# A change to a kernel

A Trainium2 kernel in raw Bass. Each change is traced through the code before it is run; then its result is given, and at the end why.

## The inputs

From the reference program:

~~~python
D_MODEL = 1024
BATCH = 1
SEQ = 256
DEPTH = 2
N_MIXERS = 2
CONV_WIDTH = 3
HEAD_DIM = 64
N_Q_HEADS = D_MODEL // HEAD_DIM
N_KV_HEADS = 4
GROUP = N_Q_HEADS // N_KV_HEADS
WINDOW = 128
BLOCK = 128
D_FF = ((8 * D_MODEL // 3 + 255) // 256) * 256
QKV_WIDTH = (N_Q_HEADS + 2 * N_KV_HEADS) * HEAD_DIM
N_CONV_LAYERS = (DEPTH + 1) // 2
N_ATTN_LAYERS = DEPTH // 2
EPS = 1e-6
DEPTH_2 = 1
N_HEADS = 8
HEAD_DIM_2 = D_MODEL // N_HEADS
ATTN_WIDTH = N_HEADS * HEAD_DIM_2
ROT_DIM = HEAD_DIM_2 // 4
ROPE_THETA = 500000.0
MOBA_BLOCK = 256
MOBA_TOPK = 3
Q_CHUNK = 32
LRU_WIDTH = D_MODEL
LRU_BLOCKS = 4
LRU_BLOCK_WIDTH = LRU_WIDTH // LRU_BLOCKS
CONV_WIDTH_2 = 4
LRU_C = 8.0
D_FF_2 = 4 * D_MODEL
NORM_EPS = 1e-6
MASK_VALUE = -1e30
SPLITS = (ATTN_WIDTH, 2 * ATTN_WIDTH, 3 * ATTN_WIDTH,
          3 * ATTN_WIDTH + LRU_WIDTH, 3 * ATTN_WIDTH + 2 * LRU_WIDTH,
          3 * ATTN_WIDTH + 2 * LRU_WIDTH + D_MODEL)
IN_COLS = 3 * ATTN_WIDTH + 2 * LRU_WIDTH + 2 * D_MODEL
def setup_inputs(seed=0):
    out = dict(first_inputs(seed))
    for name, value in second_inputs(seed + 1).items():
        if name != "x":
            out[name + "_2"] = value
    return out
def setup_inputs(seed=0):
    import zlib
    import numpy as np
    out = dict(_drawn_inputs(seed))
    spreads = {}
    factors = {'attn_q_gain': 5.0,
     'attn_k_gain': 4.958,
     'attn_sinks': 27.234,
     'conv_b_2': 3.382,
     'b_rg_a_2': 58.897,
     'b_rg_i_2': 33.669,
     'mlp_post_norm_2': 2.728}
    for name, (base, spread) in spreads.items():
        noise = np.random.default_rng([zlib.crc32(name.encode()), seed]).standard_normal(out[name].shape)
        drawn = base * np.exp(spread * noise) if base else spread * noise
        out[name] = jnp.asarray(drawn.astype(out[name].dtype))
    for name, factor in factors.items():
        out[name] = (out[name] * factor).astype(out[name].dtype)
    return out
~~~

## The kernel

This version passes the check below. Parts that the changes do not touch are left out, as marked.

~~~python
from contextlib import ExitStack
import concourse.bass as bass
from concourse import mybir
import numpy as np
F32 = mybir.dt.float32
F32R = mybir.dt.float32r
ACT = mybir.ActivationFunctionType
ALU = mybir.AluOpType
AX = mybir.AxisListType
P = 128
TOK = 256
D = 1024
KT = D // P
WARMING = 9
EPS = 1e-6
# ... lines 16 to 21 left out
ROWS = 48
PIECE = 8 * P
BIG = 1e30
BODIES = [("bx", 4), ("c", 2), ("o", 2), ("up0", 11), ("dn0", 6),
          ("qkv", 3), ("wo", 2), ("up1", 11), ("dn1", 6),
# ... lines 27 to 33 stand in the diff
for _name, _n in BODIES:
    B0[_name], T0[_name] = _b, _t
# ... lines 36 to 41 stand in the diff
for _name in ("bx", "up0", "dn0", "up1", "dn1", "mup", "mdn"):
    S0[_name] = _s
    _s += KT if _name in ("dn0", "dn1", "mdn") else TILES[_name]
def blocks_of(n):
    for name in ("dn0", "dn1"):
        first = 4 * B0[name]
        if first <= n < first + 24:
            return GROUP_K[(n - first) // 2 % 3][1]
    return 8
def chunk_offset(c):
    short = 0
    for name in ("dn0", "dn1"):
        first = 2 * B0[name]
        short += sum(1 for j in range(4) if first + 3 * j + 2 < c)
    return c * 2 * P * PIECE - short * 2 * P * 2 * P
# ... lines 57 to 65 left out
CON = {"ones": 0, "half": 128, "ident": 256, "mask": 384, "cos": 768, "sin": 1024}
# ... lines 67 to 71 left out
def build(nc, bias_in_dram, x_in, stream, vecs_in, sinks_in, cons_in, out):
    with ExitStack() as ctx:
        sb = lambda n, s, d=F32: ctx.enter_context(nc.sbuf_tensor(n, s, d))
        sem = lambda n: ctx.enter_context(nc.semaphore(n))
        raw = sb("raw", [P, 4, 2 * PIECE])
        whi = sb("whi", [P, 4, 8, P], F32R)
        wlo = sb("wlo", [P, 4, 8, P], F32R)
        x = sb("x", [P, KT, TOK])
        xa = sb("xa", [P, KT, 2, TOK], F32R)
# ... lines 81 to 85 left out
        sq = sb("sq", [P, 2, TOK])
        ssum = sb("ssum", [P, TOK])
        lnms = sb("lnms", [P, TOK])
        rbc = sb("rbc", [P, TOK])
        vecs = sb("vecs", [P, NVEC])
        cons = sb("cons", [P, NCON])
        sinks = sb("sinks", [P, 4 * PAIRS1])
        nsinks = sb("nsinks", [P, 4 * PAIRS1])
        kgain = sb("kgain", [P, 1])
        lamb = sb("lamb", [P, 6, KT])
        lam8 = sb("lam8", [P, KT])
        nlam8 = sb("nlam8", [P, KT])
        rtmp = sb("rtmp", [ROWS, 2, TOK])
        rcos = sb("rcos", [P, TOK])
# ... lines 100 to 105 stand in the diff
        esink = sb("esink", [P, 2, 4])
        rden = sb("rden", [P, 2, 4])
        region = ExitStack()
        hid = region.enter_context(nc.sbuf_tensor("hid", [P, 32, 2, TOK], F32R))
        mres = region.enter_context(nc.sbuf_tensor("mres", [P, KT, TOK], F32))
# ... lines 111 to 116 left out
        sb1 = lambda n, s: region1.enter_context(nc.sbuf_tensor(n, s, F32))
# ... lines 118 to 125 left out
        rq = sb1("rq", [P, 32])
        sb1("unused1", [P, 22 * 2 * TOK - (12 + 2 + 2 + 2) * TOK - 2 * 2 * 2 * 384 - 2 * 384 - 64])
        bias = sb1("bias", [P, HEADS1, 3 * P])
        region1.close()
        region2 = ExitStack()
# ... lines 131 to 137 stand in the diff
        rr = sb2("rr", [P, KT, TOK])
        g2 = sb2("g2", [P, KT, TOK])
        ga = sb2("ga", [P, KT, TOK])
        gl = sb2("gl", [P, KT, TOK])
        sc2 = sb2("sc2", [P, 2, 3 * P])
        pr2 = sb2("pr2", [P, 2, 3 * P])
        pt2 = sb2("pt2", [P, 2, 3 * P])
        region2.close()
        mix = q2
        bank = [ctx.enter_context(nc.psum_tensor(f"bank{i}", [P, 512], F32)) for i in range(8)]
        STAT, ATT, OUT = 4, 5, 7
        HSUM = 3 * P
        con = lambda name, n, rows=P: cons[0:rows, CON[name]:CON[name] + n]
        vec = lambda name, i: vecs[:, VEC[name] + i:VEC[name] + i + 1]
        small_in = sem("small_in")
        vecs_loaded = sem("vecs_loaded")
# ... lines 154 to 159 stand in the diff
        spilled = sem("spilled")
        pre_added = sem("pre_added")
        scaled = sem("scaled")
        hval_ready = sem("hval_ready")
        relu_ready = sem("relu_ready")
        emptied = sem("emptied")
# ... lines 166 to 208 left out
        lam_step = sem("lam_step")
        lam_act = sem("lam_act")
        tables_ready = sem("tables_ready")
        rot_out = sem("rot_out")
# ... lines 213 to 220 stand in the diff
        xc_lo = sem("xc_lo")
        ix_ready = sem("ix_ready")
        a_ready = sem("a_ready")
        m_step = sem("m_step")
# ... lines 225 to 241 left out
        stored = sem("stored")
        SPLIT = {"mix0": 0, "cy": 8, "ffn0": 16, "hid0": 24, "mix1": 46, "ffn1": 54, "hid1": 62, "pre2": 84,
                 "mpre": 92, "hid2": 100}
        SCALED = {"bx": 0, "up0": 16, "up1": 38}
# ... lines 246 to 256 stand in the diff
            return bank[4 + 2 * (part % 2) + m // 2][:, m % 2 * TOK:(m % 2 + 1) * TOK]
        def q_bank(t):
            return bank[t if t < 4 else 2 + t % 2][:, 0:TOK]
        def conv_acc(t):
            return bank[ATT + t % 2][:, 0:TOK]
        def head_of(r):
            i, odd = divmod(r - HEAD_AT, 3)
# ... lines 264 to 273 left out
        def _(sp):
            sp.dma_start(vecs[:], vecs_in).then_inc(vecs_loaded, 16)
            sp.dma_start(x[:, 0:4, :], x_in[:, 0:4, :]).then_inc(x_loaded[0], 16)
            for p in range(4):
                at = chunk_offset(p // 2)
                src = stream[at:at + 2 * P * PIECE].rearrange("(p n) -> p n", p=P)
                half = slice(p % 2 * PIECE, (p % 2 + 1) * PIECE)
                sp.dma_start(raw[:, p // 2, half], src[:, half])\
                  .then_inc(first_raw[p // 2] if p % 2 == 0 else raw_loaded[p // 2], 16)
                if p == 1:
                    sp.dma_start(x[:, 4:8, :], x_in[:, 4:8, :]).then_inc(x_loaded[1], 16)
            def load(b, h, offset, size, waits):
                if waits:
                    if h == 1:
                        sp.wait_ge(lo_ready, 4 * b - 4)
                    sp.wait_ge(raw_loaded[h], 16 * b)
                    if h == 0:
                        sp.wait_ge(lo_ready, 4 * b - 6)
# ... lines 292 to 297 stand in the diff
                        load(first + i, h, chunk_offset(2 * first) + (2 * i + h) * 2 * P * PIECE, 2 * PIECE, True)
                repeat(sp, count, body)
            sp.dma_start(cons[:], cons_in).then_inc(small_in, 16)
            sp.dma_start(sinks[:], sinks_in).then_inc(small_in, 16)
            for h in range(2):
                sp.wait_ge(raw_loaded[h], 16)
                load(1, h, chunk_offset(2 + h), 2 * PIECE, False)
            loads(2, 5)
            sp.dma_start(bias[:].rearrange("p h k -> p (h k)"), bias_in_dram).then_inc(bias_in, 16)
            loads(7, B0["dn0"] - 7)
            for name, after in (("dn0", "qkv"), ("dn1", "x2")):
                for c in range(12):
# ... lines 310 to 316 stand in the diff
                else:
                    sp.wait_ge(final_pool, t - 5)
                sp.dma_start(out[:, t, :], x[:, t, :]).then_inc(stored, 16)
            sp.wait_ge(stored, 16 * KT)
        @block.tensor
        def _(pe):
            def blocks(slot, X, tiles, dst, first, last, at=0):
                narrow = dst[:, 0:TOK]
                for i0 in range(0, len(tiles), 2):
                    pair = [(i, tiles[i]) for i in range(i0, min(i0 + 2, len(tiles)))]
                    for i, k in pair:
                        if dst.shape[1] == 2 * TOK:
                            pe.matmul(dst, whi[:, slot, at + i, :], X[:, k, :, :], start=first and i == 0, stop=False)
                        else:
                            pe.matmul(narrow, whi[:, slot, at + i, :], X[:, k, 0, :], start=first and i == 0,
                                      stop=False)
                            pe.matmul(narrow, whi[:, slot, at + i, :], X[:, k, 1, :], start=False, stop=False)
                    for i, k in pair:
                        ins = pe.matmul(narrow, wlo[:, slot, at + i, :], X[:, k, 0, :],
                                        start=False, stop=last and i == len(tiles) - 1)
                return ins
            ring = bank[0:4]
            def acc(i, wide=False):
                return ring[i % 4][:, 0:2 * TOK if wide else TOK]
            def stat(norm):
                if norm == 0:
                    pe.wait_ge(small_in, 32)
                pe.wait_ge(sq_added, SQ0[norm + 1])
                ins = pe.matmul(bank[STAT][:, 0:TOK], con("ones", P), ssum[:], start=True, stop=norm not in LATE)
# ... lines 346 to 355 stand in the diff
                    if step == "norm":
                        if norm is not None:
                            stat(norm)
                        continue
                    a, b, p = step
                    n, tile = 4 * B0[name] + p, T0[name] + p
                    if a == 0:
                        pe.wait_ge(lo_ready, n + 1)
                        if tile >= 4:
                            pe.wait_ge(emptied, tile - 3)
                    for k in range(a, b):
# ... lines 367 to 369 left out
                        ins = blocks(p, X, [k], acc(p, name in S0), k == 0, k == KT - 1, at=k)
                    if b == KT:
                        ins.then_inc(piece_done, 1)
# ... lines 373 to 377 left out
            def rest(name, X):
                count = dict(BODIES)[name] - 1
                def body(i):
                    for p in range(4):
                        pe.wait_ge(lo_ready, 4 * (B0[name] + 1 + i) + p + 1)
                        pe.wait_ge(emptied, T0[name] + 4 * (1 + i) + p - 3)
                        blocks(p, X, range(8), acc(p, name in S0), True, True).then_inc(piece_done, 1)
                repeat(pe, count, body)
            def gated_down(name, split_at):
                for q in range(24):
                    g, c, m = q // 6, q // 2 % 3, q % 2
                    k0, kts = GROUP_K[c]
                    n, tile = 4 * B0[name] + q, T0[name] + 4 * g + m + (2 if c == 2 else 0)
                    pe.wait_ge(lo_ready, n + 1)
# ... lines 392 to 395 left out
                    if c != 1:
                        pe.wait_ge(emptied, tile - 3)
                    blocks(n % 4, hid, range(k0, k0 + kts), acc(tile, c < 2), c != 1, c >= 1)\
                        .then_inc(piece_done, 1)
# ... lines 400 to 404 left out
            def c_tiles():
                for i in range(8):
                    pe.wait_ge(lo_ready, 4 * B0["c"] + i + 1)
                    pe.wait_ge(emptied, T0["c"] + i - 3)
                    blocks(i % 4, xa, range(8), acc(i), True, True).then_inc(piece_done, 1)
# ... lines 410 to 415 left out
            def head_sums(t):
# ... lines 417 to 421 left out
                else:
# ... lines 423 to 425 left out
                    for tb in range(2):
                        at = HSUM + 2 * tb
                        ins = pe.matmul(bank[ATT][:, at:at + 2], sq[:, t % 2, tb * P:(tb + 1) * P],
                                        con("half", P)[:, 0:P:P // 2], start=True, stop=True)
                    ins.then_inc(head_stat, 1)
            def q_tile(t, half):
                if half == 0:
                    pe.wait_ge(lo_ready, 4 * B0["qkv"] + t + 1)
                    pe.wait_ge(emptied, T0["qkv"] + t - 1)
                ins = blocks(t % 4, xa, range(4 * half, 4 * half + 4), q_bank(t), half == 0, half == 1, at=4 * half)
                if half == 1:
                    ins.then_inc(piece_done, 1)
# ... lines 438 to 444 left out
            pe.wait_ge(emptied, T0["qkv"] + 4)
            for f in range(2):
                for tb in range(2):
                    ins = pe.transpose(bank[OUT][:, (2 * tb + f) * P:(2 * tb + f + 1) * P],
                                       qkv[:, 2 + f, tb * P:(tb + 1) * P], con("ident", P))
            ins.then_inc(v_turned, 1)
            head_sums(4)
            def scores1(i):
                if i >= 1:
                    pe.wait_ge(masked, i)
                pe.wait_ge(emptied, T0["qkv"] + 4 + i + 1)
                for cols, q_cols, k_cols in ((slice(0, P), slice(0, P), slice(0, P)),
                                             (slice(P, 3 * P), slice(P, 2 * P), slice(0, 2 * P))):
                    for h in range(2):
                        rows = slice(64 * h, 64 * h + 64)
                        ins = pe.matmul(bank[h][:, cols], qkv[rows, 4 + i, q_cols],
                                        qkv[rows, i // 4, k_cols], start=True, stop=True)
                ins.then_inc(scores, 1)
            def turn1(i):
# ... lines 464 to 466 left out
                for h in range(2):
                    for j in range(3):
                        ins = pe.transpose(bank[ATT + h][:, j * P:(j + 1) * P], pr1[:, i % 2, h, j * P:(j + 1) * P],
                                           con("ident", P))
                ins.then_inc(pt_turned, 1)
            def values1(i):
# ... lines 473 to 475 left out
                for h in range(2):
# ... lines 477 to 482 left out
                    ins = pe.matmul(o[:, P:2 * P], v[1], pt[:, 2 * P:3 * P], start=False, stop=True)
                ins.then_inc(att_out, 1)
            pe.wait_ge(k_ready, 2)
            pe.wait_ge(v_ready, 1)
            for s in range(PAIRS1 + 1):
# ... lines 488 to 491 left out
                if s == 6:
                    ring = bank[2:4] + bank[0:2]
                    pe.wait_ge(emptied, T0["qkv"] + 11)
# ... lines 495 to 506 left out
                if s == 6:
                    pe.wait_ge(emptied, T0["qkv"] + 12)
                    first_body("wo", xb, None, att_lo, 0, [(0, 4, 1)])
                if s == 8:
                    first_body("wo", xb, None, att_lo, 0, [(5, 6, p) for p in range(4)])
                if s >= 1:
                    values1(s - 1)
            first_body("wo", xb, None, att_lo, 0, [(6, 7, p) for p in range(4)] + [(7, 8, p) for p in range(4)])
            rest("wo", xb)
# ... lines 516 to 529 stand in the diff
                if i >= 2:
                    pe.wait_ge(masked, h - 1)
                else:
                    pe.wait_ge(rg_emptied, 16)
                b = bank[ATT + i % 2]
                pe.matmul(b[:, 0:P], q2[:, i, 0:P], k2[:, i, 0:P], start=True, stop=True)
                pe.matmul(b[:, P:3 * P], q2[:, i, P:2 * P], k2[:, i, :], start=True, stop=True)\
                  .then_inc(scores, 1)
            def turn2(i):
                h = PAIRS1 + i
                pe.wait_ge(probs, i + 1)
# ... lines 541 to 547 stand in the diff
                ins.then_inc(pt_turned, 1)
# ... lines 549 to 554 stand in the diff
                v = [vtok2[:, tb, i * HD2:(i + 1) * HD2] for tb in range(2)]
                pt = pt2[:, i % 2, :]
                pe.matmul(o[:, 0:P], v[0], pt[:, 0:P], start=True, stop=True)
# ... lines 558 to 565 stand in the diff
                    turn2(head_of(r - 4))
                if head_of(r - 5) is not None:
                    values2(head_of(r - 5))
            first_body("x2", xa, NORM["pre2"], split_lo, SPLIT["pre2"], STAIR)
            for r in range(4, AT["ba"]):
                n = R0 + r
                pe.wait_ge(lo_ready, n + 1)
                if AT["rg"] <= r < AT["v2"]:
                    part = r - AT["rg"]
                    if part < 2:
                        pe.wait_ge(xc_lo, 4 * part + 4)
                    if part == 0:
                        pe.wait_ge(rbc_ready, NORM["pre2"] + 1)
                        pe.wait_ge(taps, 3 * KT)
                    if part >= 2:
                        pe.wait_ge(rg_emptied, 4 * (part - 1))
                    for m in range(4):
# ... lines 583 to 595 stand in the diff
            rest("ba", xb)
            first_body("bl", xa, None, lru_lo, 0, STAIR)
            rest("bl", xa)
            first_body("out2", xb, None, mrg_lo, 0, STAIR)
            rest("out2", xb)
# ... lines 601 to 603 left out
            first_body("mup", xa, NORM["mpre"], split_lo, SPLIT["mpre"], ONE_BY_ONE)
            rest("mup", xa)
            for q in range(32):
                g, c, m = q // 8, q // 2 % 4, q % 2
                n, tile = 4 * B0["mdn"] + q, T0["mdn"] + 4 * g + m + (2 if c == 3 else 0)
                pe.wait_ge(lo_ready, n + 1)
                if q in (0, 6):
                    pe.wait_ge(split_lo, SPLIT["hid2"] + (24 if q == 0 else 32))
                if c in (0, 3):
                    pe.wait_ge(emptied, tile - 3)
                blocks(n % 4, hid, range(8 * c, 8 * c + 8), acc(tile, c < 3), c in (0, 3), c >= 2)\
                    .then_inc(piece_done, 1)
            stat(NORM["mpost"])
        @block.scalar
        def _(act):
            def round_weights(b, p, kts=8, free=True):
                if free:
                    if p % 2 == 0:
                        act.wait_ge(raw_loaded[p // 2], 16 * b + 16)
                    act.wait_ge(piece_done, 4 * b + p - 3)
                slot = (b % 2) * 2 + p // 2
# ... lines 625 to 632 stand in the diff
                act.wait_ge(piece_done, n + 1)
                act.activation(spill[:, slot, :], ring[slot][:, TOK:2 * TOK], ACT.Copy).then_inc(spilled, 1)
            def square(t, norm, src):
                if t >= 2:
                    act.wait_ge(sq_added, SQ0[norm] + max(1, t - 2))
                elif norm > 0 and t == 0:
                    act.wait_ge(sq_added, SQ0[norm])
                elif norm > 0:
                    act.wait_ge(stat_ready, norm)
                act.activation(sq[:, t % 2, :], src, ACT.Square).then_inc(squared, 1)
            def norm_tile(t, gain, norm):
                act.activation(xa[:, t, 0, :], x[:, t, :], ACT.Copy, scale=vec(gain, t)).then_inc(split_hi, 1)
                square(t, norm, x[:, t, :])
            LOGS = "natural_log_exp_and_others"
            def rms(norm):
                act.wait_ge(stat_ready, norm + 1)
                act.activation(lnms[:], bank[STAT][:, 0:TOK], ACT.Ln, scale=1.0 / D, bias=EPS).then_inc(ln_ready, 1)
                act.wait_ge(ln_ready, norm + 1)
                act.activation(rbc[:], lnms[:], ACT.Exp, scale=-0.5).then_inc(rbc_ready, 1)
            act.preload_act_table_set(LOGS)
            act.wait_ge(vecs_loaded, 16)
            def first_tiles(tiles):
                for t in tiles:
                    act.activation(xa[:, t, 0, :], x[:, t, :], ACT.Copy, scale=vec("mix0", t)).then_inc(split_hi, 1)
# ... lines 657 to 664 left out
            act.wait_ge(raw_loaded[0], 16)
# ... lines 666 to 672 left out
            act.wait_ge(raw_loaded[1], 16)
            round_weights(0, 3, free=False)
            first_squares(range(6, 8))
            def decay_constant(q):
                if q == 1:
                    act.wait_ge(lam_step, 2)
                    act.activation(lamb[:, 1, :], lamb[:, 0, :], ACT.Exp, scale=-1.0).then_inc(lam_act, 1)
                if q == 3:
                    act.wait_ge(lam_step, 3)
                    act.activation(lamb[:, 3, :], lamb[:, 2, :], ACT.Ln).then_inc(lam_act, 1)
            def first_tap(t):
                act.wait_ge(u_ready, t + 1)
                act.activation(cv[:, t, :], u[:, t, 0:TOK], ACT.Copy, scale=vec("conv", t)).then_inc(tap_ready, 1)
# ... lines 686 to 695 left out
            for t in range(8):
# ... lines 697 to 699 left out
                act.wait_ge(emptied, T0["c"] + t + 1)
                act.activation(xb[:, t, 0, :], z[:, t % 4, :], ACT.Copy).then_inc(split_hi, 1)
            def residual_part(name, gain, norm):
                act.preload_act_table_set(LOGS)
                for t in range(8):
                    next_weights(4 * B0[name] + t)
                    act.wait_ge(emptied, T0[name] + t + 1)
# ... lines 707 to 749 left out
            def head_rstd(i):
                cols = slice(4 * i, 4 * i + 4)
                act.wait_ge(head_stat, 3 + i)
                act.activation(lnq[:, cols], bank[ATT][:, HSUM:HSUM + 4], ACT.Ln, scale=1.0 / HD1,
                               bias=EPS).then_inc(head_ln, 1)
# ... lines 755 to 770 left out
            act.activation(vtok[:].rearrange("p a b -> p (a b)"), bank[OUT][:, :], ACT.Copy).then_inc(v_ready, 1)
            head_rstd(0)
            def exps1(i):
# ... lines 774 to 777 left out
                for b in range(2):
                    cols = slice(0, P) if b == 0 else slice(P, 3 * P)
# ... lines 780 to 783 left out
                act.activation(esink[:, s, :], mx[:, s, :], ACT.Exp).then_inc(exped, 1)
            def copy_turned1(i):
# ... lines 786 to 788 left out
                for h in range(2):
                    ins = act.activation(pt1[:, h, :], bank[ATT + h][:, 0:3 * P], ACT.Copy)
                ins.then_inc(pt_ready, 1)
            def copy_out1(i):
# ... lines 793 to 798 left out
                act.activation(xb[:, i, 0, :], z[:, i % 2, :], ACT.Copy).then_inc(att_hi, 1)
# ... lines 800 to 811 left out
            ring = bank[2:4] + bank[0:2]
# ... lines 813 to 821 left out
            def copy_turned(i, pt):
# ... lines 823 to 826 left out
                act.activation(pt[:, i % 2, :], bank[STAT][:, 0:3 * P], ACT.Copy).then_inc(pt_ready, 1)
# ... lines 828 to 830 left out
            def beside(r):
                if 0 <= r - CONV_AT < 16:
                    t = (r - CONV_AT) // 2
                    if r % 2 == 0:
                        act.wait_ge(emptied, T0["x2"] + t + 1)
# ... lines 836 to 838 left out
                        act.activation(conv_acc(t), xl[:, t, 0:TOK], ACT.Identity, scale=vec("conv2", t),
                                       bias=vec("convb2", t)).then_inc(tap0, 1)
                    if r % 2 == 0 and t >= 1:
                        act.wait_ge(taps, 3 * t)
                        act.activation(xb[:, t - 1, 0, :], xc[:, t - 1, :], ACT.Copy).then_inc(xc_hi, 1)
                if r == CONV_AT + 16:
                    act.wait_ge(taps, 24)
                    act.activation(xb[:, 7, 0, :], xc[:, 7, :], ACT.Copy).then_inc(xc_hi, 1)
                for first, at in ((0, AT["q2"] + 1), (8, AT["k2"] + 1)):
                    if 0 <= r - at < 8:
                        j = first + r - at
                        src, t = ring[j % 4], j % 8
                        act.wait_ge(emptied, T0["q2" if j < 8 else "k2"] + t + 1)
                        act.wait_ge(pad2_ready, 1)
                        if j >= 2:
# ... lines 854 to 865 stand in the diff
                        if t == 0:
                            act.wait_ge(lam_step, 10)
                            act.wait_ge(rg_emptied, 8)
                        if t >= 2:
                            act.wait_ge(m_step, t - 1)
                        act.activation(gate[:, t % 2, :], rr[:, t, :], ACT.Tanh, scale=lam8[:, t:t + 1])
                        act.activation(rr[:, t, :], rr[:, t, :], ACT.Exp, scale=nlam8[:, t:t + 1]).then_inc(a_ready, 1)
# ... lines 873 to 875 left out
                if r - AT["v2"] in (16, 17):
                    half = slice(0, 6) if r == AT["v2"] + 16 else slice(6, KT)
                    act.wait_ge(m_step, 6 if r == AT["v2"] + 16 else KT)
                    act.activation(xl[:, half, 0:TOK], xl[:, half, 0:TOK], ACT.Sqrt).then_inc(mult_ready, 1)
                if head_of(r - 5) is not None:
                    i = head_of(r - 5)
                    act.wait_ge(att_out, PAIRS1 + i + 1)
                    act.activation(xb[:, i, 0, :], bank[OUT][:, 0:TOK], ACT.Copy).then_inc(att_hi, 1)
# ... lines 884 to 887 left out
                if r == AT["v2"] + 28:
                    act.wait_ge(emptied, T0["g2"] + 8)
                    act.activation(g2[:], g2[:], ACT.Gelu_apprx_tanh).then_inc(gelu_ready, 1)
                if r == AT["ba"] - 1:
                    act.wait_ge(emptied, T0["ga"] + 8)
                    act.activation(ga[:], ga[:], ACT.Sigmoid).then_inc(gates_ready, 1)
            for r in range(AT["ba"]):
                n = R0 + r
                if AT["rg"] <= r < AT["v2"]:
                    part = r - AT["rg"]
                    next_weights(n)
                    act.wait_ge(piece_done, n + 1)
                    for m in range(4):
                        t = 4 * (part % 2) + m
                        act.activation((rr if part < 2 else ga)[:, t, :], rg_acc(part, m), ACT.Sigmoid,
                                       bias=vec("ba" if part < 2 else "bi", t)).then_inc(rg_emptied, 1)
                else:
# ... lines 905 to 910 stand in the diff
                for k in range(t - 1, t if t < 7 else 8):
                    if k >= 0:
                        act.wait_ge(lru_ready, k + 1)
                        act.activation(xa[:, k, 0, :], xc[:, k, :], ACT.Copy).then_inc(lru_hi, 1)
                if t == 1:
                    act.wait_ge(emptied, T0["gl"] + 8)
                    act.activation(gl[:], gl[:], ACT.Sigmoid).then_inc(gates_ready, 1)
            def merged_hi(t):
                act.wait_ge(merged, t + 1)
                act.activation(xb[:, t, 0, :], z[:, t % 4, :], ACT.Copy).then_inc(mrg_hi, 1)
            for t in range(8):
                next_weights(4 * B0["bl"] + t)
# ... lines 923 to 925 left out
            for t in range(8):
# ... lines 927 to 929 left out
                act.wait_ge(emptied, T0["out2"] + t + 1)
# ... lines 931 to 940 left out
            def up_hi(tile, slot):
# ... lines 942 to 944 left out
                act.activation(upsq[:, slot, :], z[:, slot, :], ACT.Square).then_inc(upsq_ready, 1)
                act.activation(hid[:, tile, 0, :], z[:, slot, :], ACT.Square).then_inc(split_hi, 1)
# ... lines 947 to 957 left out
            for q in range(32):
# ... lines 959 to 963 left out
                if q // 2 % 4 == 3:
                    act.wait_ge(emptied, T0["mdn"] + 4 * (q // 8) + q % 2 + 3)
                    square(t, NORM["mpost"], mres[:, t, :])
                    if t >= 6:
                        act.wait_ge(squared, 8 * NORM["mpost"] + t + 1)
                        act.activation(mres[:, t, :], mres[:, t, :], ACT.Copy, scale=vec("mpost", t))\
# ... lines 970 to 972 left out
        def _(dve):
            def rest_weights(b, p, kts=8, free=True):
                dve.wait_ge(hi_ready, 4 * b + p + 1)
                if free:
                    dve.wait_ge(piece_done, 4 * b + p - 3)
                slot = (b % 2) * 2 + p // 2
                src = raw[:, slot, (p % 2) * kts * P:(p % 2 + 1) * kts * P]
# ... lines 980 to 987 stand in the diff
                return ring[i % 4][:, 0:TOK]
            def sum_tile(at, slot, dst):
                dve.wait_ge(spilled, at + 1)
                dve.tensor_tensor(dst, acc(slot), spill[:, slot, :], ALU.add).then_inc(emptied, 1)
            def scale_sum(tile, at, slot):
                dve.wait_ge(emptied, tile + 1)
                dve.tensor_tensor(z[:, slot, :], z[:, slot, :], rbc[:], ALU.mult).then_inc(scaled, 1)
            def scale_tile(n, slot, dst, by=None):
                dve.wait_ge(piece_done, n + 1)
                dve.tensor_tensor(dst, acc(slot), rbc[:] if by is None else by, ALU.mult).then_inc(emptied, 1)
# ... lines 998 to 1007 left out
            dve.scalar_tensor_tensor(out=kgain[:], in0=vec("qg", 0), scalar=HD1 ** -0.5, in1=vec("kg", 0),
                                     op0=ALU.mult, op1=ALU.mult).then_inc(kgain_ready, 1)
# ... lines 1010 to 1018 left out
            def decay_constant(q):
                lam = vecs[:, VEC["lam"]:VEC["lam"] + KT]
                L = [lamb[:, i, :] for i in range(6)]
                if q == 0:
                    dve.tensor_scalar(L[5], lam, -1.0, None, ALU.mult).then_inc(lam_step, 1)
# ... lines 1024 to 1032 left out
                if q == 4:
                    dve.wait_ge(lam_step, 5)
                    dve.wait_ge(lam_act, 2)
                    dve.tensor_tensor(L[4], L[3], L[0], ALU.mult).then_inc(lam_step, 1)
# ... lines 1037 to 1040 left out
                    dve.tensor_tensor(L[4], L[4], L[1], ALU.mult).then_inc(lam_step, 1)
# ... lines 1042 to 1046 left out
                    dve.tensor_scalar(nlam8[:], L[3], -8.0, None, ALU.mult).then_inc(lam_step, 1)
                if q == 5:
                    dve.wait_ge(small_in, 32)
                    dve.tensor_scalar(nsinks[:], sinks[:], -1.0, None, ALU.mult).then_inc(nsinks_ready, 1)
# ... lines 1051 to 1060 left out
            def conv_taps(t0):
                for tap in (1, 2):
                    for t in (t0, t0 + 1):
# ... lines 1064 to 1067 left out
                        dve.scalar_tensor_tensor(out=cv[:, t, :], in0=u[:, t, tap:TOK + tap],
                                                 scalar=vec("conv", 8 * tap + t), in1=cv[:, t, :],
                                                 op0=ALU.mult, op1=ALU.add).then_inc(conv_step, 1)
# ... lines 1071 to 1155 left out
            def mask1(i):
# ... lines 1157 to 1159 left out
                for b in range(2):
                    cols = slice(0, P) if b == 0 else slice(P, 3 * P)
                    for h in range(2):
                        j = 4 * i + 2 * b + h
                        ins = dve.scalar_tensor_tensor(out=sc1[:, s, h, cols], in0=bank[h][:, cols],
# ... lines 1165 to 1191 left out
            ring = bank[2:4] + bank[0:2]
# ... lines 1193 to 1196 left out
            dve.memset(xl[:, :, 0:3], 0.0).then_inc(pad2_ready, 1)
            def mask2(i):
# ... lines 1199 to 1202 left out
                dve.scalar_tensor_tensor(out=sc2[:, s, :], in0=bank[ATT + s][:, 0:3 * P], scalar=HD2 ** -0.5,
                                         in1=con("mask", 3 * P), op0=ALU.mult, op1=ALU.add).then_inc(masked, 1)
                dve.wait_ge(masked, h + 1)
                dve.tensor_reduce(mx[:, s, 0:1], sc2[:, s, 0:P], AX.X, ALU.max)
                dve.tensor_reduce(mx[:, s, 1:2], sc2[:, s, P:3 * P], AX.X, ALU.max).then_inc(maxed, 1)
                dve.wait_ge(maxed, h + 1)
                dve.tensor_scalar(nmx[:, s, :], mx[:, s, :], -1.0, None, ALU.mult).then_inc(negmax, 1)
# ... lines 1210 to 1221 left out
            def beside(r):
                if 0 <= r - CONV_AT < 17:
# ... lines 1224 to 1226 left out
                    for j in ((2, 3) if odd else (1,)):
# ... lines 1228 to 1233 left out
                        dve.scalar_tensor_tensor(out=xc[:, t, :] if j == 3 else conv_acc(t),
                                                 in0=xl[:, t, j:j + TOK], scalar=vec("conv2", 8 * j + t),
                                                 in1=conv_acc(t), op0=ALU.mult, op1=ALU.add).then_inc(taps, 1)
                if 0 <= r - AT["v2"] - 2 < 16 and (r - AT["v2"]) % 2 == 0:
                    t = (r - AT["v2"] - 2) // 2
                    dve.wait_ge(a2_ready, t + 1)
                    dve.scalar_tensor_tensor(out=xl[:, t, 0:TOK], in0=sq[:, t % 2, :], scalar=1.0,
                                             in1=gate[:, t % 2, :], op0=ALU.add, op1=ALU.mult).then_inc(m_step, 1)
                if 0 <= r - AT["v2"] - 20 < 8:
# ... lines 1243 to 1245 left out
                    dve.tensor_tensor_scan(xc[:, t, :], rr[:, t, :], xl[:, t, 0:TOK], 0.0, ALU.mult, ALU.add)\
# ... lines 1247 to 1251 left out
                if head_of(r - 5) is not None:
                    i = head_of(r - 5)
                    dve.wait_ge(att_hi, PAIRS1 + i + 1)
                    dve.tensor_tensor(xb[:, i, 1, :], bank[OUT][:, 0:TOK], xb[:, i, 0, :].bitcast(F32),
                                      ALU.subtract).then_inc(att_lo, 1)
            for r in range(AT["ba"]):
                n = R0 + r
# ... lines 1259 to 1276 stand in the diff
                    next_weights(n)
                beside(r)
            for t in range(8):
                dve.wait_ge(piece_done, 4 * B0["ba"] + t + 1)
                dve.wait_ge(gates_ready, 1)
                dve.tensor_tensor(ga[:, t, :], acc(t), ga[:, t, :], ALU.mult).then_inc(emptied, 1)
                next_weights(4 * B0["ba"] + t)
                for k in range(t - 1, t if t < 7 else 8):
                    if k >= 0:
                        dve.wait_ge(lru_hi, k + 1)
                        dve.tensor_tensor(xa[:, k, 1, :], xc[:, k, :], xa[:, k, 0, :].bitcast(F32), ALU.subtract)\
# ... lines 1288 to 1293 left out
            for t in range(8):
                dve.wait_ge(piece_done, 4 * B0["bl"] + t + 1)
                dve.tensor_tensor(z[:, t % 4, :], acc(t), gl[:, t, :], ALU.mult).then_inc(emptied, 1)
# ... lines 1297 to 1300 left out
            for t in range(8):
                dve.wait_ge(piece_done, 4 * B0["out2"] + t + 1)
                dve.tensor_copy(mix[:, t, :], acc(t)).then_inc(emptied, 1)
                next_weights(4 * B0["out2"] + t)
            def post_scaled(src, gain, t, done, base):
                if t >= 2:
                    dve.wait_ge(done, base + t - 1)
                dve.scalar_tensor_tensor(out=z[:, t % 2, :], in0=src[:, t, :], scalar=vec(gain, t), in1=rbc[:],
                                         op0=ALU.mult, op1=ALU.mult).then_inc(post_step, 1)
# ... lines 1310 to 1322 left out
            def squared_up(i):
                for p in range(4):
# ... lines 1325 to 1330 left out
                    dve.wait_ge(emptied, T0["mup"] + 4 * i + p + 1)
                    dve.scalar_tensor_tensor(out=z[:, p, :], in0=z[:, p, :], scalar=0.0, in1=rbc[:],
                                             op0=ALU.max, op1=ALU.mult).then_inc(relu_ready, 1)
# ... lines 1334 to 1337 left out
            for q in range(32):
# ... lines 1339 to 1341 left out
                if q // 2 % 4 == 3:
                    dve.wait_ge(piece_done, 4 * B0["mdn"] + q + 1)
                    dve.wait_ge(emptied, T0["mdn"] + 4 * (q // 8) + q % 2 + 1)
                    dve.tensor_tensor(mres[:, t, :], acc(2 + q % 2), mres[:, t, :], ALU.add).then_inc(emptied, 1)
# ... lines 1346 to 1353 left out
        def _(pool):
# ... lines 1355 to 1409 left out
            for i in range(PAIRS1 + 1):
                if i < PAIRS1:
# ... lines 1412 to 1414 left out
                    for b in range(2):
                        cols, n = (slice(0, P), P) if b == 0 else (slice(P, 3 * P), 2 * P)
                        ins = pool.tensor_tensor(pr1[:, s, :, cols], pr1[:, s, :, cols],
# ... lines 1418 to 1478 left out
def _stream(w):
    out = []
    def columns(m, cols, rows=slice(0, D)):
        out.append(_chunk(m, rows, cols))
    def cols(start):
# ... lines 1484 to 1545 left out
    for first, sign in ((0, -1.0), (32, 1.0)):
# ... lines 1547 to 1552 left out
    before = np.where(k > q, q + P - k, BIG)
# ... lines 1554 to 1589 left out
~~~

## The check

Each version is built for the chip and then run in the instruction-level simulator with its race detector on. The run must end, and the outputs must be finite and agree with the reference within bounds. A version can fail by a data race, a semaphore race, a deadlock, NaN or inf, wrong values, a read of memory that it has not written, or a refusal by the build. The simulator fills memory that was never written with NaN and refuses most reads of bytes that still belong to an earlier tile.

## Change 1, to the kernel above

~~~diff
--- before.py
+++ after.py
@@ -27,7 +27,7 @@
           ("x2", 2), ("q2", 2), ("k2", 2), ("rg", 1), ("v2", 2), ("g2", 2), ("ga", 2), ("gl", 2),
           ("ba", 2), ("bl", 2), ("out2", 2), ("mup", 8), ("mdn", 8)]
 TILES = {"bx": 16, "c": 8, "o": 8, "up0": 44, "dn0": 16, "qkv": 12, "wo": 8, "up1": 44, "dn1": 16,
-         "x2": 8, "q2": 8, "k2": 8, "rg": 0, "v2": 8, "g2": 8, "ga": 8, "gl": 8,
+         "x2": 8, "q2": 8, "k2": 8, "rg": 0, "v2": 4, "g2": 8, "ga": 8, "gl": 8,
          "ba": 8, "bl": 8, "out2": 8, "mup": 32, "mdn": 16}
 B0, T0 = {}, {}
 _b = _t = 0
@@ -36,6 +36,7 @@
     _b += _n
     _t += TILES[_name]
 ALL_BODIES = _b
+UNIT_BODIES = ("v2",)
 GROUP_K = [(0, 8), (8, 8), (16, 6)]
 S0 = {}
 _s = 0
@@ -100,6 +101,8 @@
         rsin = sb("rsin", [ROWS, TOK])
         upsq = sb("upsq", [P, 4, TOK])
         scratch = sb("scratch", [P, 1])
+        lntok = sb("lntok", [P, 4])
+        rtok = sb("rtok", [P, 4])
         mx = sb("mx", [P, 2, 4])
         nmx = sb("nmx", [P, 2, 4])
         den = sb("den", [P, 2, 4])
@@ -131,7 +134,6 @@
         sb2 = lambda n, s: region2.enter_context(nc.sbuf_tensor(n, s, F32))
         q2 = sb2("q2", [P, HEADS2, TOK])
         k2 = sb2("k2", [P, HEADS2, TOK])
-        vfm = sb2("vfm", [P, 2, TOK])
         vtok2 = sb2("vtok2", [P, 2, D])
         xl = sb2("xl", [P, KT, TOK + 3])
         xc = sb2("xc", [P, KT, TOK])
@@ -154,6 +156,7 @@
         x_loaded = [sem("x_loaded0"), sem("x_loaded1")]
         first_raw = [sem("first_raw0"), sem("first_raw1")]
         raw_loaded = [sem("raw_loaded0"), sem("raw_loaded1")]
+        unit_loaded = [sem("unit_loaded0"), sem("unit_loaded1")]
         hi_ready = sem("hi_ready")
         lo_ready = sem("lo_ready")
         piece_done = sem("piece_done")
@@ -213,8 +216,8 @@
         rot_prod = sem("rot_prod")
         a2_ready = sem("a2_ready")
         roped = sem("roped")
-        v2_turned = sem("v2_turned")
-        v2_ready = sem("v2_ready")
+        lntok_ready = sem("lntok_ready")
+        rtok_ready = sem("rtok_ready")
         tap0 = sem("tap0")
         taps = sem("taps")
         xc_hi = sem("xc_hi")
@@ -246,11 +249,16 @@
         NORM = {"mix0": 0, "ffn0": 1, "mix1": 2, "ffn1": 3, "pre2": 4, "post2": 5, "mpre": 6, "mpost": 7}
         LATE = {NORM[name] for name in ("mix0", "post2", "mpre", "mpost")}
         SQ0 = [sum(6 if m in LATE else 7 for m in range(n)) for n in range(9)]
+        in_units = [b for name in UNIT_BODIES for b in range(B0[name], B0[name] + dict(BODIES)[name])]
+        def UNITS(b):
+            return b in in_units
         R0 = 4 * B0["x2"]
         AT = {name: 4 * B0[name] - R0 for name in ("x2", "q2", "k2", "rg", "v2", "g2", "ga", "gl", "ba")}
         CONV_AT = AT["q2"] - 4
         HEAD_AT = AT["v2"] + 5
         DST = {"x2": xl, "q2": q2, "k2": k2, "g2": g2, "ga": ga, "gl": gl}
+        def k_pairs(raw_slot, i):
+            return raw_slot.rearrange("p (m k c) -> p k m c", m=4, c=P)[:, 2 * i:2 * i + 2, :, :]
         def segment_of(r):
             return [name for name in AT if AT[name] <= r][-1]
         def rg_acc(part, m):
@@ -292,6 +300,15 @@
                     sp.wait_ge(x_loaded[1], 16)
                 src = stream[bass.ds(offset, P * size)].rearrange("(p n) -> p n", p=P)
                 sp.dma_start(raw[:, (b % 2) * 2 + h, 0:size], src).then_inc(raw_loaded[h], 16)
+            def load_half(b, h, chunks):
+                if h == 1:
+                    sp.wait_ge(lo_ready, 4 * b - 4)
+                sp.wait_ge(raw_loaded[h], 16 * b)
+                if h == 0:
+                    sp.wait_ge(lo_ready, 4 * b - 6)
+                dst = raw[:, (b % 2) * 2 + h, :].rearrange("p (g m k) -> p g m k", g=2, m=2)
+                for g, loaded in enumerate((raw_loaded, unit_loaded)):
+                    sp.dma_start(dst[:, g, :, :], chunks[:, g, :, h * 4 * P:(h + 1) * 4 * P]).then_inc(loaded[h], 16)
             def loads(first, count):
                 def body(i):
                     for h in range(2):
@@ -310,7 +327,13 @@
                     load(B0[name] + c // 2, c % 2, chunk_offset(2 * B0[name] + c), 2 * GROUP_K[c % 3][1] * P, True)
                 if after == "qkv":
                     loads(B0["qkv"], B0["dn1"] - B0["qkv"])
-            loads(B0["x2"], ALL_BODIES - B0["x2"])
+            loads(B0["x2"], B0["v2"] - B0["x2"])
+            for j in range(2):
+                first = chunk_offset(2 * (B0["v2"] + j))
+                chunks = stream[first:first + 4 * P * PIECE].rearrange("(g p m k) -> p g m k", g=2, p=P, m=2)
+                for h in range(2):
+                    load_half(B0["v2"] + j, h, chunks)
+            loads(B0["g2"], ALL_BODIES - B0["g2"])
             for t in (0, 1, 6, 2, 3, 7, 4, 5):
                 if t < 6:
                     sp.wait_ge(final, t + 1)
@@ -346,10 +369,22 @@
                 if norm in LATE:
                     pe.wait_ge(squared, 8 * norm + 8)
                     ins = pe.matmul(bank[STAT][:, 0:TOK], con("ones", P), sq[:, 1, :], start=False, stop=True)
+                if norm == NORM["pre2"]:
+                    for t in range(2):
+                        ins = pe.matmul(bank[STAT][:, TOK + 2 * t:TOK + 2 * t + 2], ssum[:, t * P:(t + 1) * P],
+                                        con("ones", 2), start=True, stop=True)
                 ins.then_inc(stat_ready, 1)
             def keep_warm(count):
                 for _ in range(count):
                     pe.matmul(bank[ATT][:, 0:TOK], con("ones", P), cons[:, 0:TOK], start=True, stop=True)
+            def unit(slot, X, k0, t, dst, first, last):
+                cols = slice(t * P, (t + 1) * P)
+                for k in range(2):
+                    hi, lo = [w[:, slot, 4 * k:4 * k + 4, :] for w in (whi, wlo)]
+                    pe.matmul(dst[:, :], X[:, k0 + k, 0, cols], hi, start=first and k == 0, stop=False)
+                    pe.matmul(dst[:, :], X[:, k0 + k, 0, cols], lo, start=False, stop=False)
+                    ins = pe.matmul(dst[:, :], X[:, k0 + k, 1, cols], hi, start=False, stop=last and k == 1)
+                return ins
             def first_body(name, X, norm, split, split_at, order):
                 seen = 0
                 for step in order:
@@ -516,14 +551,6 @@
             first_body("up1", xa, NORM["ffn1"], split_lo, SPLIT["ffn1"], STAIR)
             rest("up1", xa)
             gated_down("dn1", SPLIT["hid1"])
-            def turn_v(t):
-                pe.wait_ge(emptied, T0["v2"] + t + 1)
-                if t >= 1:
-                    pe.wait_ge(v2_ready, t)
-                for tb in range(2):
-                    ins = pe.transpose(bank[STAT][:, tb * P:(tb + 1) * P], vfm[:, t % 2, tb * P:(tb + 1) * P],
-                                       con("ident", P))
-                ins.then_inc(v2_turned, 1)
             def scores2(i):
                 h = PAIRS1 + i
                 pe.wait_ge(roped, 8 + i + 1)
@@ -541,7 +568,7 @@
                 if i >= 1:
                     pe.wait_ge(pt_ready, h)
                 else:
-                    pe.wait_ge(v2_ready, 8)
+                    pe.wait_ge(rtok_ready, 1)
                 for j in range(3):
                     ins = pe.transpose(bank[STAT][:, j * P:(j + 1) * P], pr2[:, i % 2, j * P:(j + 1) * P],
                                        con("ident", P))
@@ -549,6 +576,7 @@
             def values2(i):
                 h = PAIRS1 + i
                 pe.wait_ge(pt_ready, h + 1)
+                pe.wait_ge(emptied, T0["v2"] + (2 if i < 4 else 4))
                 if i >= 1:
                     pe.wait_ge(att_lo, h)
                 o = bank[OUT]
@@ -558,8 +586,6 @@
                 pe.matmul(o[:, P:2 * P], v[0], pt[:, P:2 * P], start=True, stop=False)
                 pe.matmul(o[:, P:2 * P], v[1], pt[:, 2 * P:3 * P], start=False, stop=True).then_inc(att_out, 1)
             def beside(r):
-                if 0 <= r - AT["v2"] - 1 < 8:
-                    turn_v(r - AT["v2"] - 1)
                 if head_of(r) is not None:
                     scores2(head_of(r))
                 if head_of(r - 4) is not None:
@@ -583,13 +609,19 @@
                         t = 4 * (part % 2) + m
                         ins = blocks(r % 4, xb, [t // 2 * 2, t // 2 * 2 + 1], rg_acc(part, m), True, True, at=2 * m)
                     ins.then_inc(piece_done, 1)
+                elif segment_of(r) == "v2":
+                    j, p = divmod(r - AT["v2"], 4)
+                    if p == 0:
+                        pe.wait_ge(emptied, T0["v2"] + 2 * j - 2)
+                        pe.wait_ge(rot_out, 14 + 2 * j)
+                    for t in range(2):
+                        ins = unit(p, xa, 2 * p, t, ring[2 * j + t], p == 0, p == 3)
+                    ins.then_inc(piece_done, 1)
                 else:
                     tile = T0[segment_of(r)] + r - AT[segment_of(r)]
                     pe.wait_ge(emptied, tile - 3)
                     if AT["q2"] <= r - 4 < AT["rg"]:
                         pe.wait_ge(rot_out, r - 4 - AT["q2"] + 1)
-                    elif AT["v2"] <= r < AT["v2"] + 4:
-                        pe.wait_ge(rot_out, 12 + r - AT["v2"] + 1)
                     blocks(r % 4, xa, range(8), acc(r), True, True).then_inc(piece_done, 1)
                 beside(r)
             first_body("ba", xb, None, att_lo, PAIRS1, IN_ORDER)
@@ -625,8 +657,18 @@
                 src = raw[:, slot, (p % 2) * kts * P:(p % 2 + 1) * kts * P]
                 act.activation(whi[:, p, 0:kts, :].rearrange("p k m -> p (k m)"), src, ACT.Copy)\
                    .then_inc(hi_ready, 1)
+            def round_unit(b, p):
+                if p % 2 == 0:
+                    act.wait_ge(raw_loaded[p // 2], 16 * b + 16)
+                    act.wait_ge(unit_loaded[p // 2], 16 * in_units.index(b) + 16)
+                act.wait_ge(piece_done, 4 * b + p - 3)
+                act.activation(whi[:, p, :, :].rearrange("p (k m) c -> p k m c", k=2),
+                               k_pairs(raw[:, (b % 2) * 2 + p // 2, :], p % 2), ACT.Copy).then_inc(hi_ready, 1)
             def next_weights(n):
-                if n + 4 < 4 * ALL_BODIES:
+                b = (n + 4) // 4
+                if UNITS(b):
+                    round_unit(b, n % 4)
+                elif n + 4 < 4 * ALL_BODIES:
                     round_weights((n + 4) // 4, n % 4, blocks_of(n + 4))
             ring = bank[0:4]
             def spill_tile(n, slot):
@@ -854,12 +896,6 @@
                             act.wait_ge(roped, j - 1)
                         act.activation(rtmp[0:16, j % 2, :], src[32:48, 0:TOK], ACT.Copy)
                         act.activation(rtmp[32:48, j % 2, :], src[0:16, 0:TOK], ACT.Copy).then_inc(rot_out, 1)
-                if 0 <= r - AT["v2"] - 1 < 8:
-                    t = r - AT["v2"] - 1
-                    act.wait_ge(v2_turned, t + 1)
-                    act.activation(vtok2[:, :, t * P:(t + 1) * P],
-                                   bank[STAT][:, 0:TOK].rearrange("p (a b) -> p a b", a=2), ACT.Copy)\
-                       .then_inc(v2_ready, 1)
                 if 0 <= r - AT["v2"] < 16:
                     t, odd = divmod(r - AT["v2"], 2)
                     if not odd:
@@ -905,6 +941,11 @@
                     if r == 0:
                         rms(NORM["pre2"])
                     next_weights(n)
+                    if r == 1:
+                        act.activation(lntok[:], bank[STAT][:, TOK:TOK + 4], ACT.Ln, scale=1.0 / D, bias=EPS)\
+                           .then_inc(lntok_ready, 1)
+                        act.wait_ge(lntok_ready, 1)
+                        act.activation(rtok[:], lntok[:], ACT.Exp, scale=-0.5).then_inc(rtok_ready, 1)
                 beside(r)
             for t in range(8):
                 next_weights(4 * B0["ba"] + t)
@@ -980,8 +1021,18 @@
                 dve.tensor_tensor(wlo[:, p, 0:kts, :].rearrange("p k m -> p (k m)"), src,
                                   whi[:, p, 0:kts, :].rearrange("p k m -> p (k m)").bitcast(F32), ALU.subtract)\
                    .then_inc(lo_ready, 1)
+            def rest_unit(b, p):
+                dve.wait_ge(hi_ready, 4 * b + p + 1)
+                dve.wait_ge(piece_done, 4 * b + p - 3)
+                dve.tensor_tensor(wlo[:, p, :, :].rearrange("p (k m) c -> p k m c", k=2),
+                                  k_pairs(raw[:, (b % 2) * 2 + p // 2, :], p % 2),
+                                  whi[:, p, :, :].rearrange("p (k m) c -> p k m c", k=2).bitcast(F32),
+                                  ALU.subtract).then_inc(lo_ready, 1)
             def next_weights(n):
-                if n + 4 < 4 * ALL_BODIES:
+                b = (n + 4) // 4
+                if UNITS(b):
+                    rest_unit(b, n % 4)
+                elif n + 4 < 4 * ALL_BODIES:
                     rest_weights((n + 4) // 4, n % 4, blocks_of(n + 4))
             ring = bank[0:4]
             def acc(i):
@@ -1259,18 +1310,22 @@
                 name = segment_of(r)
                 if name == "rg":
                     next_weights(n)
+                elif name == "v2":
+                    j, p = divmod(r - AT["v2"], 4)
+                    if p == 3:
+                        dve.wait_ge(piece_done, n + 1)
+                        dve.wait_ge(rtok_ready, 1)
+                        for t in range(2):
+                            dve.tensor_scalar(vtok2[:, t, 512 * j:512 * (j + 1)], ring[2 * j + t][:, :],
+                                              rtok[:, 2 * t:2 * t + 1], None, ALU.mult).then_inc(emptied, 1)
+                    next_weights(n)
                 else:
                     t = r - AT[name]
                     if r == 0:
                         rms(NORM["pre2"])
                     if name == "ga" and t == 0:
                         dve.wait_ge(ix_ready, KT)
-                    if name == "v2":
-                        if t >= 2:
-                            dve.wait_ge(v2_turned, t - 1)
-                        dst = vfm[:, t % 2, :]
-                    else:
-                        dst = xl[:, t, 3:TOK + 3] if name == "x2" else DST[name][:, t, :]
+                    dst = xl[:, t, 3:TOK + 3] if name == "x2" else DST[name][:, t, :]
                     if name == "q2" and t == 0:
                         dve.wait_ge(tables_ready, 2)
                     scale_tile(n, r, dst, rcos[:] if name in ("q2", "k2") else None)
~~~

### Trace

1. Hunks, in order.
   - `TILES["v2"]` goes 8 to 4, shifting every later `T0`. `UNIT_BODIES` is new.
   - `lntok` and `rtok` `[P, 4]` are added, and `vfm` (2 KiB per partition, region2) goes.
   - Semaphores: pair `unit_loaded` added, `v2_turned`/`v2_ready` replaced by `lntok_ready`/`rtok_ready`. Helpers `in_units`, `UNITS` and `k_pairs` are added.
   - SP: `load_half` issues two DMAs per half slot, one on `raw_loaded[h]`, one on `unit_loaded[h]`. The final `loads` is split around v2.
   - PE: `stat` writes four more columns of `bank[STAT]`; `unit` is added; `turn_v` goes; `turn2` and `values2` wait differently; the v2 loop uses `ring[2*j+t]`.
   - ACT: `round_unit`, no turned copy, `rtok` made at r = 1.
   - DVE: `rest_unit`, and four wide drains into `vtok2`.

2. Constants. Summing `BODIES`: x2 starts at body 47, q2 49, k2 51, rg 53, v2 54, g2 56, ba 62. `R0` = 188; `AT` is q2 8, k2 16, rg 24, v2 28, g2 36. `T0` is k2 188, rg 196, v2 196, g2 200 (formerly 204). v2 now makes four `emptied` increments, two at r = 31 and two at r = 35, which matches its 4.

3. PSUM reuse around v2. k2 tiles 4 and 5 use ring[0] and ring[1]; tiles 6 and 7 use ring[2] and ring[3]. For j = 0 PE waits `emptied` 194, so k2 tiles 0 to 5 are drained, and `rot_out` 14 covers ACT's reads of q2's 8 and k2's first 6. For j = 1 the values are 196 and 16. g2 tile 0 (r = 36, ring[0]) waits 197, tile 1 198, tile 2 (ring[2]) 199, tile 3 200: each is exactly the drain of that bank. The rg groups sit in banks 4 to 7. Closed.

4. Is the weight layout right? `chunks` is `g=2, p, m=2, k=1024`, so g is a chunk and m a piece, with 8 row blocks of 128 columns. Half h takes columns 512h on, blocks 4h to 4h+3. The slot is (g m)(k c) = 4×4×128, which is what `k_pairs` unfolds with `m=4`. Piece p takes blocks 2(p%2) and the next from half p//2: global blocks 2p, 2p+1. `unit(p, xa, 2*p, ...)` uses `X[:, 2p+k, ...]` and `whi[:, slot, 4*k:4*k+4, :]`, so contraction rows agree. Output is tokens by 512 features, 2 KiB, one bank. The drain target `512 * j` plus m·128 + c is the feature read by `values2`. All three hi/lo products remain. Values are right.

5. The operands: stationary 128 columns, moving 512, the full bank; the Trainium skill's tensor engine page gives 128×512 as the maximum moving operand. `k_pairs` has three free dims beyond the partition, for ACT and DVE on SBUF. `rtok[:, 2*t:2*t+1]` is a legal `[P, 1]` scalar. The two new tensors hold 32 bytes per partition, while region2 shrinks.

6. New statistic. `stat` writes `bank[STAT]` columns 256 to 259: tokens on partitions, ones as moving operand, so each is a sum of squares per token. The added start=True matmuls follow a finished group, so cleared bits hurt nothing. ACT reads them at r = 1, after `rms` waited `stat_ready`. Can PE's rg part 0 (bank 4, r = 24) overtake that read? It waits `xc_lo` 4, which needs `xc_hi`, issued by ACT from r ≥ 4, after `act.wait_ge(lntok_ready, 1)` held ACT for the Ln. Ordered. DVE waits `rtok_ready` 1 before the drain.

7. Removed waits. `turn2(0)` waited `v2_ready` 8 because the turned tiles shared `bank[STAT]`; they are gone, and the rg reads of bank 4 are covered by `rg_emptied` 16 in `scores2`. `values2` now waits `emptied` 198 for heads 0 to 3 and 200 for later ones: the drains of `vtok2`. PE reaches `values2(0)` at r = 38, after the last v2 unit at r = 35, so no cycle appears.

8. Slot handoff of weights. `round_unit` and `rest_unit` wait `piece_done` 4b+p−3, as their neighbours do; piece 4b+p−4 used slot p. DVE's read of raw follows `hi_ready`, which follows ACT's load waits. The load of body 56 into body 54's slots waits `lo_ready` 218 (h = 0) or 220 (h = 1): both pieces of the half are used. `raw` is safe from overwrite.

9. Counting on the load semaphores. `raw_loaded[h]` gains 16 per body, and `load_half` opens with `sp.wait_ge(raw_loaded[h], 16 * b)`, so one DMA at a time is outstanding on it. What does the same for `unit_loaded[h]`? Body 54 issues its g = 1 DMA on `unit_loaded[0]`. Body 55, h = 0, waits `raw_loaded[0]` ≥ 880, reached by body 54's g = 0 DMA alone, and `lo_ready` ≥ 214, pieces 212 and 213 of body 53. No `unit_loaded` wait stands on SP.

10. Can a transitive edge close it? ACT waits `unit_loaded[0]` ≥ 16 only in `round_unit(54, 0)`, piece 216. A `lo_ready` of 214 precedes it. For h = 1, `lo_ready` ≥ 216 means pieces to 215, again all of body 53. So neither half of body 55 depends on any consumer of body 54's g = 1 data. Queue order does not help: the Trainium skill's DMA page says completion is not FIFO per issuing engine, and that two DMAs in flight sharing one semaphore can fill each other's count.

11. Consequence. Body 54's and body 55's g = 1 DMAs may both be outstanding on `unit_loaded[0]`. `act.wait_ge(unit_loaded[p // 2], 16 * in_units.index(b) + 16)` at index 0 asks for 16, which a mix of the two DMAs' increments can meet while part of body 54's second half has not landed. The index 1 wait for 32 needs both and is sound. The same holds for `unit_loaded[1]`.

12. Weighing. Layout, banks, drains, statistic and removed waits all close. What stays open is the index 0 wait on `unit_loaded`: the unordered increments follow from the program order on every schedule, though stale bytes appear only on some. The forecast is a semaphore race reported at that wait; the associated raw read before landing would be its secondary form.

Verdict before the run: it fails with a semaphore race (chance of passing: 10 in 100).

### Result

The version failed with a semaphore race.

~~~text
SemaphoreRace: Activation (I-7454) waits for semaphore $108 unit_loaded0 >= 16, which can be met by SP (I-433) (incremented it to 16) and also by SP (I-441) (incremented it to 32): on hardware the wait may pass after either.
~~~

## Trying a fix

Steps 9 to 11 found this: I-433 is body 54's DMA on `unit_loaded0`, I-441 body 55's, and I-7454 the index 0 wait for 16 in `round_unit`. `load_half` must wait for 16 per earlier unit body on `unit_loaded[h]`; this also covers `unit_loaded1`.

~~~diff
--- before.py
+++ after.py
@@ -307,4 +307,6 @@
                 if h == 0:
                     sp.wait_ge(lo_ready, 4 * b - 6)
+                if in_units.index(b) > 0:
+                    sp.wait_ge(unit_loaded[h], 16 * in_units.index(b))
                 dst = raw[:, (b % 2) * 2 + h, :].rearrange("p (g m k) -> p g m k", g=2, m=2)
                 for g, loaded in enumerate((raw_loaded, unit_loaded)):
~~~

Body 55's DMA on each `unit_loaded[h]` now follows completion of body 54's, so its increments come after those the index 0 wait counts. The new wait depends only on a DMA already issued, so it cannot deadlock; counts and space stay unchanged. The remaining risk is a second fault in the new statistic, the shifted region2 or the wide drains, although the trace's steps 3 to 8 hold on the printed lines. Chance of passing: 85 in 100.

The patched version passed the check.

The pass confirms the cure in the simulator; the message names `unit_loaded0` alone, and the same fault on `unit_loaded1` is read from the code. The patched version was not run on a chip. The wait precedes both of body 55's DMAs of a half, so the one on `raw_loaded[h]` also gives up its overlap with body 54's DMA on `unit_loaded[h]`. The forecast's "steps 3 to 8 hold on the printed lines" goes too far: step 4 needs the left-out `_chunk`, step 6 left-out DVE lines. No other printed place needs mending.

## Why change 1 failed

A wait for at least a count is safe against a further increment ordered after the wait, or after the increments that it counted; body 55's was ordered after neither. The Trainium skill's DMA page gives the chip's side: stale data seen in one test program on trn2; this kernel was not run there. Before the change, v2's loads used `raw_loaded[h]` alone, with a wait for `16 * b` before each.

The trace in hindsight. The forecast before the run was right, with the real cause. Steps 9 to 11 decided it. The recount agrees: x2 starts at body 47, v2 at 54, raw count 880, `emptied` 194 to 200.

Step 6 is loose in "issued by ACT from r ≥ 4": with `CONV_AT` 4 and `t >= 1`, the first `xc_hi` comes at r = 6; its order still holds. That step also rested on left-out DVE lines for `xc_lo`, and step 4 on the left-out `_chunk` layout. The patched version's pass settles, in the simulator, the doubts on layout, banks and removed waits. No second fault showed.

To carry over. When a change splits a load into two DMAs on separate semaphores, check for each semaphore that the next DMA which raises it is ordered after the increments that an earlier wait counts, or after that wait itself. A wait of the issuing engine on that semaphore, or on a count that its consumer raises after its own wait, gives this order; here the wait on the sibling's semaphore alone, `raw_loaded[h]`, whose DMA is issued before the one on `unit_loaded[h]`, did not.
